# A change to a kernel

A Trainium2 kernel in Tile. Each change is traced through the code before it is run; then its result is given, and at the end why.

## The inputs

From the reference program:

~~~python
D_MODEL = 1024
BATCH = 1
SEQ = 1024
DEPTH = 2
NORM_EPS = 1e-6
GDN_HEADS = 4
GDN_HEAD_DIM = 128
GDN_WIDTH = GDN_HEADS * GDN_HEAD_DIM
GDN_CHUNK = 64
CONV_WIDTH = 4
GDN_COLS = 4 * GDN_WIDTH + 2 * GDN_HEADS
RWKV_HEADS = 8
RWKV_HEAD_DIM = 64
RWKV_WIDTH = RWKV_HEADS * RWKV_HEAD_DIM
DECAY_LORA = 64
AAA_LORA = 64
GATE_LORA = 128
RWKV_COLS = 3 * RWKV_WIDTH + DECAY_LORA + AAA_LORA + GATE_LORA
RWKV_GN_EPS = 64e-5
MIX_WIDTH = GDN_WIDTH + RWKV_WIDTH
LRU_WIDTH = D_MODEL
LRU_BLOCKS = 4
LRU_BLOCK = LRU_WIDTH // LRU_BLOCKS
LRU_C = 8.0
D_FF = -(-8 * D_MODEL // (3 * 256)) * 256
kernel_name = 'hybrid_gdn_rwkv7_rglru_block'
~~~

The reference program's inputs, by name, type and shape:

~~~text
x: float32 [1, 1024, 1024]
c: float32 [1, 1024]
norm_pre: float32 [2, 2, 1024]
norm_post: float32 [2, 2, 1024]
ada_w: float32 [2, 2, 1024, 3072]
ada_b: float32 [2, 2, 3072]
ffn_w_gate: float32 [2, 1024, 2816]
ffn_w_up: float32 [2, 1024, 2816]
ffn_w_down: float32 [2, 2816, 1024]
mix_w_in: float32 [1, 1024, 3848]
mix_w_out: float32 [1, 1024, 1024]
gdn_conv_w: float32 [1, 4, 1536]
gdn_a_log: float32 [1, 4]
gdn_dt_bias: float32 [1, 4]
gdn_norm_w: float32 [1, 128]
rwkv_mu: float32 [1, 1792]
rwkv_w0: float32 [1, 512]
rwkv_w2: float32 [1, 64, 512]
rwkv_a0: float32 [1, 512]
rwkv_a2: float32 [1, 64, 512]
rwkv_g2: float32 [1, 128, 512]
rwkv_k_k: float32 [1, 512]
rwkv_k_a: float32 [1, 512]
rwkv_r_k: float32 [1, 8, 64]
rwkv_ln_w: float32 [1, 512]
rwkv_ln_b: float32 [1, 512]
lru_w_in: float32 [1, 1024, 2048]
lru_conv_w: float32 [1, 4, 1024]
lru_conv_b: float32 [1, 1024]
lru_wa: float32 [1, 4, 256, 256]
lru_ba: float32 [1, 1024]
lru_wx: float32 [1, 4, 256, 256]
lru_bx: float32 [1, 1024]
lru_lambda: float32 [1, 1024]
lru_w_out: float32 [1, 1024, 1024]
~~~

## The kernel

This version passes the check below. Parts that the changes do not touch are left out, as marked.

~~~python
import math
from contextlib import ExitStack
from itertools import chain, cycle
import numpy as np
import concourse.bass as bass
import concourse.tile as tile
from concourse import mybir
from concourse._compat import with_exitstack
F32 = mybir.dt.float32
F32R = mybir.dt.float32r
F16 = mybir.dt.float16
BF16 = mybir.dt.bfloat16
AF = mybir.ActivationFunctionType
ALU = mybir.AluOpType
PSUM = bass.MemoryType.PSUM
DRAM = bass.MemoryType.DRAM
T, D, DFF = 1024, 1024, 2816
KD = D // 128
NF = DFF // 128
NORM_EPS = 1e-6
GN_EPS = 64e-5
EXPM05 = math.exp(-0.5)
PEK = (1, 3, 5, 7)
MIX0 = 12
FIRST_BG = 2
DEEP_F = 10
COUNTS = ((33, 24, 13), (25, 28, 25))
F_BANKS = ("mm", "mm", "es", "sb", "sa", "sa", "sa", "sb")
M_BANKS = ("mm", "mm", "es", "sa", "mm", "mm", "es", "sa")
G_TAGS = ("p",) * 6 + ("s1",) * 4 + ("cy",) * 6 + ("ar",) * 2 + ("s2",) * 2 + ("e",) * 2
RSCALE = 1024.0
NC32 = 832
G_LEVELS = 7
R_LEVELS = 6
NC16 = 128 + 64 + G_LEVELS * 128 + R_LEVELS * 64 + 512
def make_constants():
    p = np.arange(128)[:, None]
    f = np.arange(128)[None, :]
    f64 = np.arange(64)[None, :]
    q = p % 64
    ident = (p == f)
# ... lines 42 to 47 left out
    reset = np.broadcast_to(np.arange(512)[None, :] % 64 != 0, (128, 512))
    parts = [ident, ones, blk, incl, below, bk, i64]
    lev = [ident, i64]
    for n in range(G_LEVELS):
        s = 1 << n
        lev.append((p // (2 * s) == f // (2 * s)) & ((p // s) % 2 == 1) & ((f // s) % 2 == 0))
    for n in range(R_LEVELS):
        s = 1 << n
        lev.append((q // (2 * s) == f64 // (2 * s)) & ((f64 // s) % 2 == 1) & ((q // s) % 2 == 0))
    return np.concatenate([np.asarray(a, np.float32) for a in parts + lev + [reset]], 1)
class Block:
    def __init__(self, ctx, tc, a, out):
        self.ctx, self.tc, self.nc, self.a, self.out = ctx, tc, tc.nc, a, out
        self.n = 0
        self.run()
    def nm(self, s):
        self.n += 1
        return f"{s}_{self.n}"
    def pool(self, name, space=None):
        if space is None:
            return self.ctx.enter_context(self.tc.tile_pool(name=name, bufs=1))
        return self.ctx.enter_context(self.tc.tile_pool(name=name, bufs=1, space=space))
    def t(self, tag, shape, dt=F32, bufs=None):
        return self.pools[tag][0].tile(list(shape), dt, name=self.nm(tag), tag=tag, bufs=bufs or self.pools[tag][1])
    def tags(self, pool, **bufs):
        for k, b in bufs.items():
            self.pools[k] = (pool, b)
    def mm(self, out, lhsT, rhs, start=True, stop=True):
        self.nc.tensor.matmul(out, lhsT=lhsT, rhs=rhs, start=start, stop=stop)
    def tr(self, out, in_, n=128):
        self.nc.tensor.transpose(out, in_, self.ident[:n, :n])
    def act(self, out, in_, func, bias=0.0, scale=1.0, accum_out=None):
        if accum_out is not None:
            return self.nc.scalar.activation(out, in_, func, bias=bias, scale=scale, accum_out=accum_out)
        return self.nc.scalar.activation(out, in_, func, bias=bias, scale=scale)
    def split(self, full, tag, eng=None):
        hi, lo = self.pair(tag)
        self.nc.vector.tensor_copy(hi, full)
        (eng or self.nc.vector).tensor_tensor(lo, full, hi, ALU.subtract)
        return hi, lo
    def rsqrt(self, ps, scale, eps_col, tag="e"):
        n = ps.shape[-1]
        s = self.t(tag, [128, n])
        self.act(s, ps, AF.Identity, bias=eps_col, scale=scale)
        y = self.t(tag, [128, n])
        self.act(y, s, AF.Abs_reciprocal_sqrt)
        q = self.t(tag, [128, n])
        self.act(q, y, AF.Square)
        self.nc.vector.scalar_tensor_tensor(s, s, -0.5, q, ALU.mult, ALU.mult)
        self.nc.vector.scalar_tensor_tensor(q, s, 1.5, y, ALU.add, ALU.mult)
        return q
    def load_w(self, w, c0, nk=KD, n=128, tag=None):
        nc = self.nc
        step = 512 // n
        out = []
        for k0 in range(0, nk, step):
            m = min(step, nk - k0)
            wf = self.t(next(self.wtags), [128, step, n])[:, :m]
            nc.sync.dma_start(wf, w[k0 * 128:(k0 + m) * 128, c0:c0 + n].rearrange("(k p) c -> p k c", p=128))
            wh = self.t(tag or "wh", [128, step, n], F32R)[:, :m]
            wl = self.t(tag or "wl", [128, step, n], F32R)[:, :m]
            nc.scalar.copy(wh, wf)
            (nc.gpsimd if self.pool_lo and (self.pool_lo > 1 or k0) else nc.vector).tensor_tensor(wl, wf, wh, ALU.subtract)
            out += [(wh[:, k], wl[:, k]) for k in range(m)]
        return out
    def now(self, steps):
        while True:
            try:
                next(steps)
            except StopIteration as e:
                return e.value
    def together(self, tasks):
        done = [0] * len(tasks)
        left = list(range(len(tasks)))
        out = [None] * len(tasks)
        while left:
            j = min(left, key=lambda j: done[j] / tasks[j][1])
            try:
                next(tasks[j][0])
                done[j] += 1
            except StopIteration as e:
                out[j] = e.value
                left.remove(j)
        return out
    def gemm_fm(self, ps, w, xs):
        self.now(self.gemm_steps(ps, w, xs))
    def gemm_steps(self, ps, w, xs):
        nk = len(xs)
        for k in range(nk):
            (wh, wl), (xh, xl) = w[k], xs[k]
            self.mm(ps, wh, xh, start=(k == 0), stop=False)
            self.mm(ps, wh, xl, start=False, stop=False)
            self.mm(ps, wl, xh, start=False, stop=(k == nk - 1))
            yield
    def run(self):
        nc, a = self.nc, self.a
        self.pools = {}
        self.bg = iter(())
        self.abufs = iter(())
        self.wtags = cycle(("wf",))
        self.pool_lo = False
        self.c = self.pool("const")
        main = self.pool("main")
        self.tags(main, wf=2, wh=3, wl=3, ht=16, yx=9, sm1=6, ss=8, e=8, jk=1)
        psum = self.pool("psum", PSUM)
        self.tags(psum, mm=2, es=1, sa=3, sb=2)
        x1, x2, x3, mT = [self.dram(n) for n in ("x1", "x2", "x3", "mT")]
        with ExitStack() as self.ctx:
            self.tags(self.pool("start"), a0=6, k0=12, k1=1, wab=1)
            E = mybir.EngineType
            with self.tc.manual_schedule(engines={E.DVE, E.PE}):
                hs, AB, others = self.start()
            others()
            self.setup_constants()
            self.mixer_params(a["mix_w_in"][0])
        with ExitStack() as self.ctx:
            self.tags(self.pool("work"), p=12, ar=2, s1=8, cy=12, s2=4, st=2, gb=2, ad=4)
            rest = self.ctx
            with ExitStack() as self.ctx:
                self.tags(self.pool("mix"), lv=2, h16=5, ch=4, sg=2, gp=4, egc=3, **{f"S{i}": 1 for i in range(8)})
                hs, AB, late = self.mixer(a["x"][0], x1, mT, hs, AB)
            self.ctx = rest
            self.tags(self.pool("deep"), wd=6)
            self.layers(hs, AB, x1, x2, x3, late)
    def deepen(self):
        self.abufs = cycle((self.g2, self.w2a2, self.k16v))
        self.wtags = cycle(("wf",) * 2 + ("wd",) * 6)
    def pair(self, tag):
        if tag == "ar":
            u = self.t(tag, [128, 2, 512], F32R)
            return u[:, 0], u[:, 1]
        return self.t(tag, [128, 512], F32R), self.t(tag, [128, 512], F32R)
    def tick(self, n=1):
        for _ in range(n):
            next(self.bg, None)
    def drain(self):
        for _ in self.bg:
            pass
    def dram(self, name):
        return self.ctx.enter_context(self.tc.tile_pool(name="d" + name, bufs=1, space=DRAM)).tile([T, D], F32, name=name)
    def setup_constants(self):
        nc, a, c = self.nc, self.a, self.c
        k16 = c.tile([128, NC16], F16, name="k16")
        for j in range(0, NC16, 512):
            n = min(512, NC16 - j)
            st = self.t("k0", [128, 512])
            nc.sync.dma_start(st[:, :n], a["consts"][:, NC32 + j:NC32 + j + n])
            nc.vector.tensor_copy(k16[:, j:j + n], st[:, :n])
        self.id16 = k16[:, 0:128]
        self.k16v = k16[:, 0:1024].bitcast(F32)
        self.i64h = k16[:, 128:192]
        self.glev = [k16[:, 192 + 128 * n:320 + 128 * n] for n in range(G_LEVELS)]
        o = 192 + 128 * G_LEVELS
        self.reset = k16[:, NC16 - 512:]
        self.rlev = [k16[:, o + 64 * n:o + 64 * n + 64] for n in range(R_LEVELS)]
    def setup_columns(self):
        nc, a, c = self.nc, self.a, self.c
        rows = lambda ap, pat, **kw: ap.rearrange(pat, **kw)
        kt = self.t("k1", [128, 384])
        nc.sync.dma_start(kt, a["consts"][:, 128:512])
        k32 = c.tile([128, 448], F32, name="k32")
        nc.sync.dma_start(k32[:, 0:128], a["consts"][:, 0:128])
        nc.sync.dma_start(k32[:, 128:448], a["consts"][:, 512:NC32])
        kr = c.tile([128, 384], F32R, name="kr")
        nc.vector.tensor_copy(kr, kt)
# ... lines 213 to 215 left out
        ks = c.tile([128, 192], F32, name="ks")
        nc.gpsimd.tensor_scalar(ks[:, 0:128], self.ident, RSCALE, 0.0, ALU.mult, ALU.add)
        nc.gpsimd.tensor_scalar(ks[:, 128:192], self.i64, RSCALE, 0.0, ALU.mult, ALU.add)
        self.idents, self.i64s = ks[:, 0:128], ks[:, 128:192]
        dv = c.tile([128, 48], F32, name="dv")
        nc.vector.memset(dv[:, 40:48], -0.5)
        self.mhalf = dv[:, 40:48]
        cc = self.t("k0", [128, 128])
        nc.sync.dma_start(cc[0:8], a["c"].rearrange("o (k p) -> (o k) p", p=128))
        pcc = self.t("mm", [128, 512])
        self.tr(pcc[:, 0:8], cc[0:8], 8)
        sc = c.tile([128, 8], F32, name="sc")
        self.act(sc, pcc[:, 0:8], AF.Silu)
        self.sc = sc
        s1 = self.t("k0", [128, 128])
        nc.sync.dma_start(s1[0:32], rows(a["norm_pre"], "l s (k p) -> (l s k) p", p=128))
        nc.sync.dma_start(s1[32:128], rows(a["ada_b"], "l s (k p) -> (l s k) p", p=128))
        small = []
        s2 = self.t("k0", [128, 128])
        spec = [("rwkv_mu", "o (k p) -> (o k) p", 14), ("rwkv_w0", "o (k p) -> (o k) p", 4),
                ("rwkv_a0", "o (k p) -> (o k) p", 4), ("rwkv_k_k", "o (k p) -> (o k) p", 4),
# ... lines 237 to 241 left out
        for name, pat, n in spec:
            src = a[name].rearrange("o (k h) d -> (o k) (h d)", h=2) if pat is None else rows(a[name], pat, p=128)
            small.append((s2[r:r + n], src))
            off[name] = r
            r += n
        s3 = self.t("k0", [128, 128])
        r3 = 0
        off3 = {}
        for name in ("lru_conv_b", "lru_ba", "lru_bx", "lru_lambda"):
            small.append((s3[r3:r3 + 8], rows(a[name], "o (k p) -> (o k) p", p=128)))
            off3[name] = r3
            r3 += 8
        cols = c.tile([128, 288], F32, name="cols")
        pc = self.t("mm", [128, 512])
        self.pre = lambda l, s: cols[:, (2 * l + s) * 8:(2 * l + s) * 8 + 8]
        self.adab = lambda l, s: cols[:, 32 + (2 * l + s) * 24:32 + (2 * l + s) * 24 + 24]
        self.eps = {}
        for i, v in enumerate((4 * NORM_EPS, 512 * NORM_EPS ** 2, NORM_EPS, GN_EPS)):
            nc.vector.memset(dv[:, 32 + i:33 + i], v)
            self.eps[v] = dv[:, 32 + i:33 + i]
        def first():
            self.tr(pc[:, 0:128], s1)
            nc.vector.tensor_copy(cols[:, 0:128], pc[:, 0:128])
# ... lines 265 to 298 left out
    def softplus(self, x, n):
        nc = self.nc
        y = self.t("sm1", [128, n])
        self.act(y, x, AF.Abs)
        self.act(y, y, AF.Exp, scale=-1.0)
        l = self.softplus_rest(y, n)
        nc.vector.scalar_tensor_tensor(l, x, 0.0, l, ALU.max, ALU.add)
        return l
    def start(self):
        nc = self.nc
        first, others, small = self.setup_columns()
        ab = self.c.tile([128, 24], F32, name="ab00")
        A, B = ab[:, 16:24], ab[:, 0:8]
        xs, ss = [], []
        x = self.a["x"][0]
        def squares(t):
            xs.append(self.load_x(x, t))
            ss.append(self.t("sm1", [128, 2]))
            for j in range(2):
                self.square_sum(xs[t][j], ss[t][:, j:j + 1])
        def scaled(t):
            r = self.rstd(ss[t])
            for u in xs[t]:
                self.act(u, u, AF.Copy, scale=r)
# ... lines 323 to 327 left out
        accs, pts, sums, hs = {}, {}, {}, []
        def add(cb, k0):
            if k0 == 0:
                accs[cb] = self.t("k0", [128, 512]), self.t("k0", [128, 512]), self.t("sa", [128, 512])
# ... lines 332 to 344 left out
        def total(cb):
            acc, row, _ = accs.pop(cb)
            sums[cb] = self.ada_total(acc, row)
        def put(cb):
            self.ada_put(ab, sums.pop(cb), cb, 0, 0)
        def turn(k):
            pts[k] = self.turned_x(xs, k, ("mm", "sb"))
        def finish(ks):
            for k in ks:
                full = self.modulated(pts.pop(k), A, B, k)
                hs.append(self.split(full, "ht", nc.gpsimd if k % 2 else None))
# ... lines 356 to 379 left out
    def ada_add(self, acc, st, k):
        if k == 0:
            self.nc.vector.tensor_scalar(acc, st, self.sc[:, 0:1], 0.0, ALU.mult, ALU.add)
        else:
            self.nc.vector.scalar_tensor_tensor(acc, st, self.sc[:, k:k + 1], acc, ALU.mult, ALU.add)
    def ada_total(self, acc, row=None):
        ps = self.t("es", [128, 512])
        for m in range(4):
            sl = slice(m * 128, (m + 1) * 128)
            self.mm(ps[:, m:m + 1], acc[:, sl], self.ones[:, 0:1], stop=row is None)
            if row is not None:
                self.mm(ps[:, m:m + 1], row[0:1, sl], self.ones[0:1, 0:1], start=False)
        return ps
    def ada_put(self, ab, ps, cb, l, s):
        nc = self.nc
        nb = self.adab(l, s)
        nc.vector.tensor_tensor(ab[:, cb * 4:cb * 4 + 4], ps[:, 0:4], nb[:, cb * 4:cb * 4 + 4], ALU.add)
        if cb in (2, 3):
            o = 4 * cb - 8
            nc.vector.scalar_tensor_tensor(ab[:, 16 + o:20 + o], ab[:, 8 + o:12 + o], 1.0, self.pre(l, s)[:, o:o + 4], ALU.add, ALU.mult)
    def ada_steps(self, l, s, tag, blocks, res, gtag):
        nc, a = self.nc, self.a
        w = a["ada_w"][l, s]
        if 0 in blocks:
            ab = self.c.tile([128, 24], F32, name=f"ab{l}{s}")
        res["G"] = []
        for cb in blocks:
            acc = self.t(tag, [128, 512])
            for k in range(KD):
                st = next(self.abufs, None)
                if st is None:
                    st = self.t(tag, [128, 512])
                nc.sync.dma_start(st, w[k * 128:(k + 1) * 128, cb * 512:(cb + 1) * 512])
                self.ada_add(acc, st, k)
                yield
            if cb < 4:
                self.ada_put(ab, self.ada_total(acc), cb, l, s)
                if cb == 3:
                    res["A"], res["B"] = ab[:, 16:24], ab[:, 0:8]
            else:
                ps = self.t("es", [128, 512])
                o = (cb - 4) * 512
                br = self.t(tag, [128, 512])
                nc.sync.dma_start(br[0:1], a["ada_b"][l, s:s + 1, 2048 + o:2560 + o])
                nc.vector.tensor_tensor(acc[0:1], acc[0:1], br[0:1], ALU.add)
                self.mm(ps, self.ones, acc)
                wp = self.t(tag, [128, 512])
                nc.sync.dma_start(wp, a["norm_post"][l, s, o:o + 512].partition_broadcast(128))
                g = self.t(gtag, [128, 512])
                nc.vector.tensor_tensor(g, ps, wp, ALU.mult)
                res["G"].append(g)
            yield
    def load_x(self, x, t, tag="yx"):
        out = []
        for j in range(2):
            u = self.t(tag, [128, 512])
            self.nc.sync.dma_start(u, x[t * 128:(t + 1) * 128, j * 512:(j + 1) * 512])
            out.append(u)
        return out
    def rstd(self, ss):
        nc = self.nc
        r = self.t("sm1", [128, 1])
        nc.vector.tensor_tensor(r, ss[:, 0:1], ss[:, 1:2], ALU.add)
        nc.vector.tensor_scalar(r, r, 1.0 / D, NORM_EPS, ALU.mult, ALU.add)
        nc.gpsimd.tensor_tensor(r, r, self.mhalf[:, 0:1], ALU.pow)
        return r
    def square_sum(self, x, col):
        self.act(self.t("jk", [128, 512], BF16), x, AF.Square, accum_out=col)
    def normed(self, x, h):
        nc = self.nc
        xs = []
        for t in range(4):
            u = self.load_x(x, 4 * h + t)
            ss = self.t("sm1", [128, 2])
            for j in range(2):
                self.square_sum(u[j], ss[:, j:j + 1])
            r = self.rstd(ss)
            for j in range(2):
                nc.vector.tensor_scalar(u[j], u[j], r, 0.0, ALU.mult, ALU.add)
            xs.append(u)
        return xs
    def turned_x(self, xs, k, banks=("mm",)):
        ps = self.t(banks[k % len(banks)], [128, 512])
        for t in range(4):
            self.tr(ps[:, t * 128:(t + 1) * 128], xs[t][k // 4][:, (k % 4) * 128:(k % 4) * 128 + 128])
        return ps
    def modulated(self, ps, A, B, k):
        full = self.t("e", [128, 512])
        self.act(full, ps, AF.Identity, bias=B[:, k:k + 1], scale=A[:, k:k + 1])
        return full
    def to_h(self, xs, A, B):
        return [self.split(self.modulated(self.turned_x(xs, k), A, B, k), "ht") for k in range(KD)]
    def prenorm(self, x, h, A, B):
        return self.to_h(self.normed(x, h), A, B)
    def down(self, lhs, w, h, x_in, x_out, Gb, banks, xtag="yx", last=False, aside=None):
        nc = self.nc
        nk = w.shape[0] // 128
        ss = [self.t("ss", [128, 2]) for _ in range(4)]
        ys = [[None, None] for _ in range(4)]
        xs = None
        def prod(ps, g, w, t, k):
            (gh, gl), (wh, wl) = g, w
            sl = slice(t * 128, (t + 1) * 128)
            self.mm(ps, gh[:, sl], wh, start=(k == 0), stop=False)
            self.mm(ps, gh[:, sl], wl, start=False, stop=False)
            self.mm(ps, gl[:, sl], wh, start=False, stop=(k == nk - 1))
        def scaled(t, half):
            self.square_sum(ps[t], ss[t][:, half:half + 1])
            y = self.t("yx", [128, 512])
            nc.vector.tensor_tensor(y, ps[t], Gb[half], ALU.mult)
            ys[t][half] = y
        def finish(t):
            r = self.rstd(ss[t])
            xt = xs[t] if xs else self.load_x(x_in, 4 * h + t)
            for j in range(2):
                nc.vector.scalar_tensor_tensor(xt[j], ys[t][j], r, xt[j], ALU.mult, ALU.add)
                nc.sync.dma_start(x_out[(4 * h + t) * 128:(4 * h + t + 1) * 128, j * 512:(j + 1) * 512], xt[j])
        for half in range(2):
            ps = [self.t(banks[4 * half + t], [128, 512]) for t in range(4)]
            tail = []
            for k in range(nk):
                g = lhs(k)
                self.tick()
                if aside and half == 0 and k == nk // 2:
                    aside()
                in_tail = last and half == 1 and k >= nk - 7
                wp, = self.load_w(w[k * 128:(k + 1) * 128], half * 512, 1, 512, "ht" if in_tail else None)
                if in_tail:
                    tail.append((k, g, wp))
                else:
                    for t in range(4):
                        prod(ps[t], g, wp, t, k)
                if half == 1 and xtag != "yx" and k == min(nk - 1, 8):
                    xs = [self.load_x(x_in, 4 * h + t, xtag) for t in range(4)]
            for t in range(4):
                for k, g, wp in tail:
                    prod(ps[t], g, wp, t, k)
                scaled(t, half)
                if tail:
                    finish(t)
        if not last:
            for t in range(4):
                finish(t)
    def ffn(self, l, h, hs):
        nc, a = self.nc, self.a
        gs = []
        for f in range(NF):
            pg = self.t("mm", [128, 512])
            self.gemm_fm(pg, self.load_w(a["ffn_w_gate"][l], 128 * f), hs)
            pu = self.t("sa", [128, 512])
            self.gemm_fm(pu, self.load_w(a["ffn_w_up"][l], 128 * f), hs)
            g = self.t("e", [128, 512])
            self.act(g, pg, AF.Silu)
            nc.vector.tensor_tensor(g, pu, g, ALU.mult)
            gs.append(self.split(g, G_TAGS[f]))
            self.tick()
            if l == h == 0 and f == DEEP_F:
                self.deepen()
        return gs, a["ffn_w_down"][l]
    def lru(self, h, hs):
        nc, a = self.nc, self.a
        tt, stt, ts = nc.vector.tensor_tensor, nc.vector.scalar_tensor_tensor, nc.vector.tensor_scalar
        w = a["lru_w_in"][0]
        col = self.col
        E = lambda: self.t("e", [128, 512])
        if h == 0:
            n = self.t("sm1", [128, 8])
            ts(n, col["lru_lambda"], -1.0, 0.0, ALU.mult, ALU.add)
            sp = self.softplus(n, 8)
            self.cp = self.c.tile([128, 32], F32, name="cp")
            ts(self.cp[:, 0:8], sp, -4.0, 0.0, ALU.mult, ALU.add)
            ts(self.cp[:, 8:16], sp, -2.0, 0.0, ALU.mult, ALU.add)
            ts(self.cp[:, 16:24], col["lru_ba"], 0.5, 0.0, ALU.mult, ALU.add)
            ts(self.cp[:, 24:32], col["lru_bx"], 0.5, 0.0, ALU.mult, ALU.add)
            self.carry = self.c.tile([128, 8], F32, name="carry")
        def branch(b):
            out = []
            for m in (2 * b, 2 * b + 1):
                ps = self.now(self.proj(w, 1024 + 128 * m, hs))
                cv = self.with_tail(ps, m, h)
                y = self.conv(ps, cv, lambda j: col["lru_conv_w"][:, 8 * j + m:8 * j + m + 1], col["lru_conv_b"][:, m:m + 1], "cy")
                out.append((y, self.split(y, "s1")))
            return out
        ys = []
        nxt = branch(0)
        for b in range(4):
            xb, xp = zip(*nxt)
            if b < 3:
                nxt = branch(b + 1)
            ms = (2 * b, 2 * b + 1)
            rs, gs = [], []
            wb = [self.load_w(a[wn][0, b], 0, 2, 256) for wn in ("lru_wa", "lru_wx")]
            for i, m in enumerate(ms):
                for out, wn, o2 in ((rs, wb[0], 16), (gs, wb[1], 24)):
                    ps = self.t("sa", [128, 512])
                    self.gemm_fm(ps, [(x[:, 128 * i:128 * i + 128], y[:, 128 * i:128 * i + 128]) for x, y in wn], xp)
                    o = E()
                    self.act(o, ps, AF.Tanh, scale=0.5, bias=self.cp[:, o2 + m:o2 + m + 1])
                    out.append(o)
            zs = []
            for i, m in enumerate(ms):
                z = self.t("cy", [128, 512])
                ps = self.now(self.proj(w, 128 * m, hs))
                self.act(z, ps, AF.Square, scale=0.044715 ** 0.5)
                stt(z, z, 1.0, ps, ALU.add, ALU.mult)
                self.act(z, z, AF.Tanh, scale=(2 / math.pi) ** 0.5)
                stt(z, z, 1.0, ps, ALU.add, ALU.mult)
                zs.append(z)
            for i, m in enumerate(ms):
                stt(xb[i], gs[i], 1.0, xb[i], ALU.add, ALU.mult)
                self.act(gs[i], rs[i], AF.Exp, scale=self.cp[:, m:m + 1], bias=self.cp[:, m:m + 1])
                self.act(rs[i], rs[i], AF.Tanh, scale=self.cp[:, 8 + m:9 + m], bias=self.cp[:, 8 + m:9 + m])
            for r, g in zip(rs, gs):
                stt(r, g, 1.0, r, ALU.add, ALU.mult)
                stt(g, r, 2.0, r, ALU.add, ALU.mult)
                self.act(g, g, AF.Sqrt, scale=-1.0)
            for i, m in enumerate(ms):
                r, g = rs[i], gs[i]
                stt(xb[i], xb[i], 0.5, g, ALU.mult, ALU.mult)
                ts(r, r, 1.0, 0.0, ALU.add, ALU.add)
                nc.vector.tensor_tensor_scan(g, r, xb[i], 0.0 if h == 0 else self.carry[:, m:m + 1], ALU.mult, ALU.add)
                if h == 0:
                    nc.vector.tensor_copy(self.carry[:, m:m + 1], g[:, 511:512])
                stt(g, g, 0.5, zs[i], ALU.mult, ALU.mult)
                ys.append(self.split(g, "p" if m < 6 else "ar"))
        return ys, a["lru_w_out"][0]
    def layers(self, hs, AB, x1, x2, x3, late):
        out = self.out[0]
        subs = [(lambda h, hs: self.ffn(0, h, hs), x1, x2), (self.lru, x2, x3), (lambda h, hs: self.ffn(1, h, hs), x3, out)]
        ids = [(0, 1), (1, 0), (1, 1)]
        res = [dict() for _ in subs]
        for n, (body, x_in, x_out) in enumerate(subs):
            if n == 0:
                self.bg = chain(self.ada_steps(0, 1, "ad", (4, 5), res[0], "st"), self.ada_steps(1, 0, "ad", range(6), res[1], "gb"))
            else:
                self.bg = self.ada_steps(*ids[n + 1], "ad", range(6), res[n + 1], "st") if n + 1 < len(subs) else iter(())
            for h in range(2):
                self.pool_lo = n == 1
                gs, wd = body(h, hs)
                self.pool_lo = False
                nxt = []
                def aside():
                    if h == 0:
                        nxt.append(self.prenorm(x_in, 1, *AB))
                    elif n + 1 < len(subs):
                        self.drain()
                        nxt.append((res[n + 1]["A"], res[n + 1]["B"]))
                        nxt.append(self.prenorm(x_out, 0, *nxt[0]))
                if h == 0:
                    late()
                self.down(lambda k: gs[k], wd, h, x_in, x_out, res[n]["G"], F_BANKS[4:] + F_BANKS[:4],
                          "p", n + 1 == len(subs) and h == 1, aside)
                late = lambda: None
                if nxt:
                    hs = nxt[-1]
                    if h:
                        AB = nxt[0]
    def mixer(self, x, x_out, mT, hs, AB):
        nc, a, c = self.nc, self.a, self.c
        w = a["mix_w_in"][0]
        self.tails = c.tile([128, 26, 3], F32, name="tails")
        r0, r1 = {}, {}
        self.bg = chain(self.ada_steps(0, 0, "ad", (4, 5), r0, "gb"), self.ada_steps(0, 1, "ad", range(4), r1, None))
        self.S = {}
        self.pool_lo = 2
        groups = [(h, i) for h in range(2) for i in (0, 4, 1, 5, 2, 6, 3, 7)]
        one, two = {}, {}
        half = {}
        def inputs(n, hs):
            h, i = groups[n]
            if i == 0:
                if h:
                    hs = self.prenorm(x, h, *AB)
                self.hs = hs
                half["sc"] = self.gdn_scalars(hs, "mm" if h else "sa")
                yield
            if i < 4:
                return (yield from self.gdn(w, hs, half["sc"], i, h))
            if i == 4:
                half["lora"] = yield from self.rwkv_lora(w, hs, h)
            return (yield from self.rwkv(w, hs, *half["lora"], i - 4, h))
        def second(n, steps):
            h, i = groups[n]
            o = yield from steps
            nc.sync.dma_start(mT[i * 128:(i + 1) * 128, h * 512:(h + 1) * 512], o)
        self.hs = hs
        bg, self.bg = self.bg, iter(())
        for n in range(len(groups) + 2):
            if n == FIRST_BG:
                self.bg = bg
            if n == len(groups):
                self.drain()
                AB = r1["A"], r1["B"]
                hs = self.prenorm(x_out, 0, *AB)
            if n == MIX0:
                while len(r0["G"]) < 2:
                    self.tick()
                self.mix_out(0, x, x_out, mT, r0["G"], M_BANKS)
            tasks, kinds = [], []
            if n >= 2:
                kind = groups[n - 2][1] >= 4
                tasks.append((second(n - 2, two.pop(n - 2)()), COUNTS[kind][2]))
                kinds.append(2)
            if 1 <= n <= len(groups):
                kind = groups[n - 1][1] >= 4
                tasks.append((one.pop(n - 1)(), COUNTS[kind][1]))
                kinds.append(1)
            if n < len(groups):
                kind = groups[n][1] >= 4
                tasks.append((inputs(n, self.hs), COUNTS[kind][0]))
                kinds.append(0)
            for kind, res in zip(kinds, self.together(tasks)):
                if kind == 1:
                    two[n - 1] = res
                elif kind == 0:
                    one[n] = res
        self.pool_lo = False
        return hs, AB, lambda: self.mix_out(1, x, x_out, mT, r0["G"], F_BANKS)
    def mix_out(self, h, x, x_out, mT, Gb, banks):
        nc = self.nc
        kept = {}
        def lhs(k):
            if k not in kept:
                u = self.t("yx" if h and k < 2 else "e", [128, 512])
                nc.sync.dma_start(u, mT[k * 128:(k + 1) * 128, h * 512:(h + 1) * 512])
                if h == 0:
                    return self.split(u, "p")
                kept[k] = self.split(u, "ht" if k > 1 else "yx")
            return kept[k]
        self.down(lhs, self.a["mix_w_out"][0], h, x, x_out, Gb, banks)
    def mixer_params(self, w):
        nc, a, c = self.nc, self.a, self.c
        g2 = c.tile([128, 512], F32, name="g2")
        nc.sync.dma_start(g2, a["rwkv_g2"][0])
        w2a2 = c.tile([128, 512], F32, name="w2a2")
        nc.sync.dma_start(w2a2[0:64], a["rwkv_w2"][0])
        nc.sync.dma_start(w2a2[64:128], a["rwkv_a2"][0])
        wab = self.t("wab", [128, KD, 8])
        nc.sync.dma_start(wab, w[:, 2048:2056].rearrange("(k p) c -> p k c", p=128))
        wabr = c.tile([128, 2, KD, 8], F32R, name="wabr")
        nc.vector.tensor_copy(wabr[:, 0], wab)
        nc.vector.tensor_tensor(wabr[:, 1], wab, wabr[:, 0], ALU.subtract)
        hd = c.tile([128, 16], F32, name="hd")
        nc.sync.dma_start(hd[:, 0:4], a["gdn_a_log"][0].partition_broadcast(128))
        nc.sync.dma_start(hd[:, 4:8], a["gdn_dt_bias"][0].partition_broadcast(128))
        self.act(hd[:, 8:12], hd[:, 0:4], AF.Exp)
        self.g2, self.w2a2, self.wabr, self.hd = g2, w2a2, wabr, hd
    def with_tail(self, ps, idx, h):
        nc = self.nc
        cv = self.t("e", [128, 515])
        if h == 0:
            nc.vector.memset(cv[:, 0:3], 0.0)
        else:
            nc.vector.tensor_copy(cv[:, 0:3], self.tails[:, idx, :])
        self.act(cv[:, 3:515], ps, AF.Copy)
        if h == 0:
            nc.vector.tensor_copy(self.tails[:, idx, :], cv[:, 512:515])
        return cv
    def proj(self, w, c0, hs):
        ps = self.t("mm", [128, 512])
        yield from self.gemm_steps(ps, self.load_w(w, c0), hs)
        self.tick()
        return ps
    def conv(self, ps, cv, wcol, bias=0.0, tag="e"):
        nc = self.nc
        y = self.t(tag, [128, 512])
        self.act(y, ps, AF.Identity, scale=wcol(3), bias=bias)
        for j in range(3):
            nc.vector.scalar_tensor_tensor(y, cv[:, j:j + 512], wcol(j), y, ALU.mult, ALU.add)
        return y
    def head_sum(self, x, mat, scale=1.0, tag="e", bank="es", more=None):
        q = self.t(tag, [128, 512])
        self.act(q, x, AF.Square, scale=scale)
        if more is not None:
            self.nc.vector.tensor_tensor(q, q, more, ALU.add)
        ps = self.t(bank, [128, 512])
        self.mm(ps, mat, q)
        return ps
    def gdn_scalars(self, hs, bank="mm"):
        nc = self.nc
        ps = self.t(bank, [128, 512])
        wh, wl = self.wabr[:, 0], self.wabr[:, 1]
        for k in range(KD):
            self.mm(ps[0:8], wh[:, k], hs[k][0], start=(k == 0), stop=False)
            self.mm(ps[0:8], wh[:, k], hs[k][1], start=False, stop=False)
            self.mm(ps[0:8], wl[:, k], hs[k][0], start=False, stop=(k == KD - 1))
        ab = self.t("e", [128, 512])
        nc.vector.tensor_copy(ab[0:8], ps[0:8])
        pt = self.t("es", [128, 512])
        for t in range(4):
            self.tr(pt[:, t * 8:t * 8 + 8], ab[0:8, t * 128:(t + 1) * 128], 8)
# ... lines 771 to 780 left out
        pg = self.t("es", [128, 512])
# ... lines 782 to 791 left out
    def gdn(self, w, hs, sc, i, h):
        q = yield from self.gdn_inputs(w, hs, i, h)
        gp = self.gp
        def first():
            c = yield from self.gdn_first(q, sc, gp, i)
            return lambda: self.gdn_second(q, sc, c, i, h)
        return first
# ... lines 799 to 817 left out
        ps = (yield from self.proj(w, 1536 + 128 * i, hs))
        th = self.t("e", [128, 512])
        self.act(th, ps, AF.Tanh, scale=0.5)
        z = self.t("e", [128, 512])
        self.act(z, ps, AF.Identity, scale=self.hnw)
# ... lines 823 to 826 left out
    def inverse(self, lev, nlev, first, one16, one32, ones, prod, shape, turn):
        nc = self.nc
        pv = lambda ps: ps.rearrange("p (c n) -> p c n", n=shape[2])
        X = Z = None
        for n in range(nlev):
# ... lines 832 to 838 left out
            if n == 0:
                prod(pw, lv, None)
                yield
                X = self.t("h16", shape, F16)
                nc.vector.tensor_tensor(X, one16, pv(pw), ALU.subtract)
                Z = self.t("h16", shape, F16)
# ... lines 845 to 848 left out
            Y = self.t("h16", shape, F16)
# ... lines 850 to 855 left out
            X = self.t(("s1" if turn else "cy") if last else "h16", shape, F32 if last else F16)
# ... lines 857 to 860 left out
            Z = self.t("h16", shape, F16)
# ... lines 862 to 865 left out
        R = self.t("h16", shape, F16)
# ... lines 867 to 869 left out
        pd = self.t("sa", [128, 512])
# ... lines 871 to 877 left out
    def gdn_first(self, q, sc, gp, i):
# ... lines 879 to 903 left out
        def prod(ps, x, y):
            for t in range(4):
                self.mm(tl(ps, t), x[:, t], self.id16 if y is None else y[:, t])
        Z = yield from self.inverse(self.glev, G_LEVELS, e, bc(self.id16), bc(self.ident), bc(self.idents), prod, S4, False)
# ... lines 908 to 914 left out
        pb = bank()
# ... lines 916 to 942 left out
    def gdn_second(self, q, sc, carry, i, h):
# ... lines 944 to 949 left out
        if h == 0:
            S = self.t(f"S{i}", [128, 128])
            nc.vector.memset(S, 0.0)
            self.S[i] = S
        for t in range(4):
            S = self.S[i]
# ... lines 956 to 978 left out
    def shifted(self, ps, idx, j, h, tag):
        nc = self.nc
        cv = self.with_tail(ps, idx, h)
        y = self.t(tag, [128, 512])
        self.act(y, ps, AF.Identity, scale=self.omu[:, j:j + 1])
        nc.vector.scalar_tensor_tensor(y, cv[:, 2:514], self.col["rwkv_mu"][:, j:j + 1], y, ALU.mult, ALU.add)
        return y
    def rwkv_lora(self, w, hs, h):
        nc = self.nc
        wdad = self.shifted((yield from self.proj(w, 2056 + 1536, hs)), 24, 12, h, "st")
        self.act(wdad[0:64], wdad[0:64], AF.Tanh)
        sgd = self.shifted((yield from self.proj(w, 2056 + 1664, hs)), 25, 13, h, "st")
        self.act(sgd, sgd, AF.Tanh, scale=0.5)
        nc.vector.tensor_scalar(sgd, sgd, 0.5, 0.5, ALU.mult, ALU.add)
        return sgd, wdad
    def rwkv_inputs(self, w, hs, sgd, wdad, p, h):
        nc = self.nc
        tt, stt, ts = nc.vector.tensor_tensor, nc.vector.scalar_tensor_tensor, nc.vector.tensor_scalar
# ... lines 997 to 999 left out
        E = lambda: self.t("e", [128, 512])
# ... lines 1001 to 1004 left out
        pa = self.t("es", [128, 512])
        self.mm(pa, self.w2a2[64:128, sl], wdad[64:128])
        ta = E()
        self.act(ta, pa, AF.Tanh, scale=0.5, bias=cl(self.ha0))
        ts(lw, lw, -0.5 * EXPM05, -0.5 * EXPM05, ALU.mult, ALU.add)
        G = E()
# ... lines 1011 to 1014 left out
        self.act(G, G, AF.Exp, scale=-1.0)
# ... lines 1016 to 1021 left out
        ar = self.t("ar", [128, 8, 2, 64])
# ... lines 1023 to 1035 left out
        pb = self.t("es", [128, 512])
# ... lines 1037 to 1041 left out
    def rwkv(self, w, hs, sgd, wdad, p, h):
        q = yield from self.rwkv_inputs(w, hs, sgd, wdad, p, h)
        def first():
            c = yield from self.rwkv_first(q)
            return lambda: self.rwkv_second(q, c, sgd, p, h)
        return first
    def rwkv_first(self, q):
        nc = self.nc
        ar, bt, kt, v, bo, egc = q
# ... lines 1051 to 1055 left out
        def each(ps, f, g, n=64):
            for c in range(8):
                for j in hh:
                    self.mm(ps[j, c * n:c * n + n], f(j, c), g(j, c))
# ... lines 1060 to 1072 left out
        def turned(x, tag):
            ps = bank()
            for i in range(4):
                self.tr(ps[:, i * 128:i * 128 + 128], x[:, i * 128:i * 128 + 128])
            yield
            y = self.t(tag, S8)
            yv, pv = y.rearrange("p (i e) n -> p i e n", e=2), ps.rearrange("p (i h n) -> p i h n", h=2, n=64)
            for e in (0, 1):
                for h in (0, 1):
                    nc.scalar.copy(yv[hh[h], :, e], pv[hh[e], :, h])
            return y
        ab, abq = yield from masked(bt, ("s1", "cy"))
        def prod(ps, x, y):
            each(ps, lambda j, c: x[j, c], (lambda j, c: self.i64h[j]) if y is None else (lambda j, c: y[j, c]))
        Z = yield from self.inverse(self.rlev, R_LEVELS, ab, bc(self.i64h), bc(self.i64), bc(self.i64s), prod, S8, True)
# ... lines 1088 to 1090 left out
        pu = bank()
# ... lines 1092 to 1095 left out
        py = bank()
# ... lines 1097 to 1107 left out
    def rwkv_second(self, q, carry, sgd, p, h):
        nc = self.nc
        ar, bt, kt, v, bo, egc = q
# ... lines 1111 to 1115 left out
        if h == 0:
            S = self.t(f"S{key}", [128, 64])
            nc.vector.memset(S, 0.0)
            self.S[key] = S
        for c in range(8):
            S = self.S[key]
# ... lines 1122 to 1155 left out
        pg = self.t("sb", [128, 512])
# ... lines 1157 to 1159 left out
INS = ["x", "c", "norm_pre", "norm_post", "ada_w", "ada_b", "ffn_w_gate", "ffn_w_up", "ffn_w_down",
# ... lines 1161 to 1164 left out
@with_exitstack
def block_kernel(ctx, tc, ins, out):
    Block(ctx, tc, ins, out)
def kernel(**inputs):
# ... lines 1169 to 1172 left out
    for name in INS + ["consts"]:
        arr = np.ascontiguousarray(make_constants() if name == "consts" else inputs[name])
        arrays[f"in_{name}_dram"] = arr
        aps[name] = nc.dram_tensor(f"in_{name}_dram", arr.shape, mybir.dt.from_np(arr.dtype), kind="ExternalInput").ap()
    out = nc.dram_tensor("out_0_dram", (1, T, D), F32, kind="ExternalOutput").ap()
# ... lines 1178 to 1182 left out
~~~

## The check

Each version is built for the chip and then run in the instruction-level simulator with its race detector on. The run must end, and the outputs must be finite and agree with the reference within bounds. A version can fail by a data race, a semaphore race, a deadlock, NaN or inf, wrong values, a read of memory that it has not written, or a refusal by the build. The simulator fills memory that was never written with NaN and refuses most reads of bytes that still belong to an earlier tile. Tile gives a tile its slot at its first write; tiles of one tag take their slots in the order in which the code first writes them, while other ready work may be reordered; a deadlock over slots is found when the kernel is built.

## Change 1, to the kernel above

~~~diff
--- before.py
+++ after.py
@@ -23,7 +23,7 @@
 PEK = (1, 3, 5, 7)
 MIX0 = 12
 FIRST_BG = 2
-DEEP_F = 10
+AHEAD = 6
 COUNTS = ((33, 24, 13), (25, 28, 25))
 F_BANKS = ("mm", "mm", "es", "sb", "sa", "sa", "sa", "sb")
 M_BANKS = ("mm", "mm", "es", "sa", "mm", "mm", "es", "sa")
@@ -152,6 +152,7 @@
         psum = self.pool("psum", PSUM)
         self.tags(psum, mm=2, es=1, sa=3, sb=2)
         x1, x2, x3, mT = [self.dram(n) for n in ("x1", "x2", "x3", "mT")]
+        self.gd = self.dram("gd", 2 * NF * 2 * 128, 512)
         with ExitStack() as self.ctx:
             self.tags(self.pool("start"), a0=6, k0=12, k1=1, wab=1)
             E = mybir.EngineType
@@ -183,8 +184,8 @@
     def drain(self):
         for _ in self.bg:
             pass
-    def dram(self, name):
-        return self.ctx.enter_context(self.tc.tile_pool(name="d" + name, bufs=1, space=DRAM)).tile([T, D], F32, name=name)
+    def dram(self, name, n=T, m=D):
+        return self.ctx.enter_context(self.tc.tile_pool(name="d" + name, bufs=1, space=DRAM)).tile([n, m], F32, name=name)
     def setup_constants(self):
         nc, a, c = self.nc, self.a, self.c
         k16 = c.tile([128, NC16], F16, name="k16")
@@ -498,7 +499,7 @@
             ps = [self.t(banks[4 * half + t], [128, 512]) for t in range(4)]
             tail = []
             for k in range(nk):
-                g = lhs(k)
+                g = lhs(k, half)
                 self.tick()
                 if aside and half == 0 and k == nk // 2:
                     aside()
@@ -520,22 +521,130 @@
         if not last:
             for t in range(4):
                 finish(t)
-    def ffn(self, l, h, hs):
+    def ffn(self, l, hs, x_in, AB):
         nc, a = self.nc, self.a
-        gs = []
+        tt = nc.vector.tensor_tensor
+        E = lambda: self.t("e", [128, 512])
+        Y = lambda: self.t("yx", [128, 512])
+        f32 = lambda x: x.bitcast(F32)
+        flat = lambda x: x.rearrange("p k c -> p (k c)")
+        b11, b21 = hs[:4], hs[4:]
+        b22, t1, t2, t3, t4 = ([] for _ in range(5))
+        raw, kept = {}, {}
+        def parts(full, eng=None):
+            wh = self.t("wh", [128, 4, 128], F32R)
+            wl = self.t("wl", [128, 4, 128], F32R)
+            nc.scalar.copy(flat(wh), full)
+            (eng or nc.vector).tensor_tensor(flat(wl), full, flat(wh), ALU.subtract)
+            return wh, wl
+        def product(ps, w, xs, start, stop):
+            wh, wl = w
+            for k in range(4):
+                xh, xl = xs[k]
+                self.mm(ps, wh[:, k], xh, start=start and k == 0, stop=False)
+                self.mm(ps, wh[:, k], xl, start=False, stop=False)
+                self.mm(ps, wl[:, k], xh, start=False, stop=stop and k == 3)
+        def fetch(name, f):
+            w = a[name][l]
+            out = []
+            for k0 in (0, 4):
+                t = self.t(next(self.wtags), [128, 4, 128])
+                nc.sync.dma_start(t, w[k0 * 128:(k0 + 4) * 128, 128 * f:128 * f + 128].rearrange("(k p) c -> p k c", p=128))
+                out.append(flat(t))
+            return out
+        def first(f):
+            raw[f] = a11, a12 = fetch("ffn_w_gate", f)
+            pa = self.t("mm", [128, 512])
+            product(pa, parts(a11, nc.gpsimd), b11, True, True)
+            c1 = E()
+            nc.scalar.copy(c1, pa)
+            product(pa, parts(a12, nc.gpsimd), b21, False, True)
+            s0 = E()
+            self.act(s0, pa, AF.Silu)
+            kept[f] = c1, s0
+        def operands():
+            xs = self.normed(x_in, 1)
+            tags = iter(("p",) * 12 + ("s1",) * 8 + ("cy",) * 12 + ("s2",) * 4 + ("ar",) * 2)
+            def split(full, n):
+                hi, lo = self.pair(next(tags)) if n == "ar" else (self.t(next(tags), [128, 512], F32R) for _ in range(2))
+                nc.scalar.copy(hi, full)
+                return hi, lo
+            for k in range(4):
+                v12 = self.modulated(self.turned_x(xs, k), *AB, k)
+                v22 = self.modulated(self.turned_x(xs, k + 4), *AB, k + 4)
+                (h1, l1), (h2, l2) = b11[k], b21[k]
+                d1 = E()
+                tt(d1, v12, f32(h1), ALU.subtract)
+                tt(d1, d1, f32(l1), ALU.subtract)
+                tt(v12, v22, v12, ALU.subtract)
+                d2 = E()
+                tt(d2, v22, d1, ALU.subtract)
+                for full, out in ((d1, t1), (d2, t2), (v12, t3), (v22, b22), (None, t4)):
+                    if full is None:
+                        tt(d2, f32(h2), d2, ALU.subtract)
+                        tt(d2, d2, f32(l2), ALU.add)
+                        full = d2
+                    if out is t4 and k > 1:
+                        hi, lo = self.pair("ar")
+                    else:
+                        hi, lo = self.t(next(tags), [128, 512], F32R), self.t(next(tags), [128, 512], F32R)
+                    nc.scalar.copy(hi, full)
+                    (nc.gpsimd if out in (t3, b22) else nc.vector).tensor_tensor(lo, full, hi, ALU.subtract)
+                    out.append((hi, lo))
+        def second(f):
+            a11, a12 = raw[f]
+            a21, a22 = fetch("ffn_w_up", f)
+            s1, s2, s3, s4 = E(), E(), E(), E()
+            nc.gpsimd.tensor_tensor(s1, a21, a22, ALU.add)
+            tt(s2, s1, a11, ALU.subtract)
+            nc.gpsimd.tensor_tensor(s3, a11, a21, ALU.subtract)
+            tt(s4, a12, s2, ALU.subtract)
+            c1, s0 = kept[f]
+            pb = self.t("es", [128, 512])
+            product(pb, parts(s2), t2, True, True)
+            u2 = Y()
+            tt(u2, pb, c1, ALU.add)
+            pd = self.t("sb", [128, 512])
+            product(pd, parts(s1), t1, True, True)
+            pc = self.t("sa", [128, 512])
+            product(pc, parts(s3), t3, True, True)
+            u3 = Y()
+            tt(u3, pc, u2, ALU.add)
+            tt(u3, pd, u3, ALU.add)
+            kept[f] = s0, s4, a22, u2, u3, pc, pd
+        def third(f):
+            s0, s4, a22, u2, u3, pc, pd = kept.pop(f)
+            product(pd, parts(s4), b22, False, True)
+            y = Y()
+            tt(y, pd, u2, ALU.add)
+            self.act(y, y, AF.Silu)
+            tt(u3, u3, y, ALU.mult)
+            product(pc, parts(a22, nc.gpsimd), t4, False, True)
+            tt(u2, pc, u2, ALU.add)
+            tt(u2, u2, s0, ALU.mult)
+            for h, g in ((1, u3), (0, u2)):
+                hi, lo = self.pair("yx")
+                nc.scalar.copy(hi, g)
+                tt(lo, g, hi, ALU.subtract)
+                for n, x in enumerate((hi, lo)):
+                    nc.sync.dma_start(self.gpart(h, f, n), f32(x))
+        first(0)
+        operands()
+        first(1)
         for f in range(NF):
-            pg = self.t("mm", [128, 512])
-            self.gemm_fm(pg, self.load_w(a["ffn_w_gate"][l], 128 * f), hs)
-            pu = self.t("sa", [128, 512])
-            self.gemm_fm(pu, self.load_w(a["ffn_w_up"][l], 128 * f), hs)
-            g = self.t("e", [128, 512])
-            self.act(g, pg, AF.Silu)
-            nc.vector.tensor_tensor(g, pu, g, ALU.mult)
-            gs.append(self.split(g, G_TAGS[f]))
+            second(f)
+            if f + 2 < NF:
+                first(f + 2)
+            third(f)
             self.tick()
-            if l == h == 0 and f == DEEP_F:
-                self.deepen()
-        return gs, a["ffn_w_down"][l]
+    def gpart(self, h, f, n):
+        r = ((h * NF + f) * 2 + n) * 128
+        return self.gd[r:r + 128]
+    def load_g(self, h, f):
+        hi, lo = self.pair(G_TAGS[f])
+        for n, x in enumerate((hi, lo)):
+            self.nc.sync.dma_start(x.bitcast(F32), self.gpart(h, f, n))
+        return hi, lo
     def lru(self, h, hs):
         nc, a = self.nc, self.a
         tt, stt, ts = nc.vector.tensor_tensor, nc.vector.scalar_tensor_tensor, nc.vector.tensor_scalar
@@ -605,31 +714,50 @@
         return ys, a["lru_w_out"][0]
     def layers(self, hs, AB, x1, x2, x3, late):
         out = self.out[0]
-        subs = [(lambda h, hs: self.ffn(0, h, hs), x1, x2), (self.lru, x2, x3), (lambda h, hs: self.ffn(1, h, hs), x3, out)]
+        subs = [(0, x1, x2), (None, x2, x3), (1, x3, out)]
         ids = [(0, 1), (1, 0), (1, 1)]
         res = [dict() for _ in subs]
-        for n, (body, x_in, x_out) in enumerate(subs):
+        for n, (l, x_in, x_out) in enumerate(subs):
             if n == 0:
                 self.bg = chain(self.ada_steps(0, 1, "ad", (4, 5), res[0], "st"), self.ada_steps(1, 0, "ad", range(6), res[1], "gb"))
+                late()
+                self.deepen()
             else:
                 self.bg = self.ada_steps(*ids[n + 1], "ad", range(6), res[n + 1], "st") if n + 1 < len(subs) else iter(())
+            gs = {}
+            if l is not None:
+                self.ffn(l, hs, x_in, AB)
             for h in range(2):
-                self.pool_lo = n == 1
-                gs, wd = body(h, hs)
-                self.pool_lo = False
+                if l is None:
+                    self.pool_lo = True
+                    ys, w = self.lru(h, hs)
+                    self.pool_lo = False
+                    lhs = lambda k, half: ys[k]
+                else:
+                    w = self.a["ffn_w_down"][l]
+                    for f in range(AHEAD if h == 0 else 0):
+                        gs[0, f] = self.load_g(0, f)
+                    def lhs(k, half):
+                        if half == 0 and h == 0 and k + AHEAD < NF:
+                            gs[0, k + AHEAD] = self.load_g(0, k + AHEAD)
+                        g = gs[h, k]
+                        if half == 1 and h == 0 and k >= 2:
+                            gs[1, k - 2] = self.load_g(1, k - 2)
+                        return g
+                    if h == 1:
+                        for f in (NF - 2, NF - 1):
+                            gs[1, f] = self.load_g(1, f)
                 nxt = []
                 def aside():
                     if h == 0:
-                        nxt.append(self.prenorm(x_in, 1, *AB))
+                        if l is None:
+                            nxt.append(self.prenorm(x_in, 1, *AB))
                     elif n + 1 < len(subs):
                         self.drain()
                         nxt.append((res[n + 1]["A"], res[n + 1]["B"]))
                         nxt.append(self.prenorm(x_out, 0, *nxt[0]))
-                if h == 0:
-                    late()
-                self.down(lambda k: gs[k], wd, h, x_in, x_out, res[n]["G"], F_BANKS[4:] + F_BANKS[:4],
-                          "p", n + 1 == len(subs) and h == 1, aside)
-                late = lambda: None
+                self.down(lhs, w, h, x_in, x_out, res[n]["G"], F_BANKS[4:] + F_BANKS[:4],
+                          "p" if l is None else "yx", n + 1 == len(subs) and h == 1, aside)
                 if nxt:
                     hs = nxt[-1]
                     if h:
@@ -698,7 +826,7 @@
     def mix_out(self, h, x, x_out, mT, Gb, banks):
         nc = self.nc
         kept = {}
-        def lhs(k):
+        def lhs(k, half):
             if k not in kept:
                 u = self.t("yx" if h and k < 2 else "e", [128, 512])
                 nc.sync.dma_start(u, mT[k * 128:(k + 1) * 128, h * 512:(h + 1) * 512])
~~~

### Trace

1. Hunks in order.
   - Constants: `DEEP_F` goes, `AHEAD = 6` comes.
   - `run`: a DRAM tile `gd` of 2·22·2·128 = 11264 rows by 512, F32.
   - `dram`: shape arguments `n`, `m`.
   - `down`: `lhs(k)` becomes `lhs(k, half)`.
   - `ffn`: rewritten for both token halves with seven products. It uses tags `wh`, `wl`, `e`, `yx`, `p`, `s1`, `cy`, `s2`, `ar`, `wf`/`wd` and banks `mm`, `es`, `sa`, `sb`. `gpart` and `load_g` are new.
   - `layers`: `late()` and `deepen()` now run before `ffn`; half 1's `prenorm` is kept only for the LRU; loads of `gd` are scheduled in `lhs`.
   - `mix_out`: its `lhs` gains `half`; its tags are unchanged.

2. `gd` indices. `r = ((h * NF + f) * 2 + n) * 128`: the first is 0; the last is ((22+21)·2+1)·128 = 11136, and 11136+128 = 11264. In bounds. `third` writes (1,f) and (0,f) for every f from 0 to 21, both parts, before any `load_g` in program order. Closed.

3. Algebra of `ffn`. Let A be gate/up by K halves and B be K halves by token halves. `s1`=A21+A22, `s2`=s1−A11, `s3`=A11−A21, `s4`=A12−s2. `d1`=B12−B11, `d2`=B22−d1, `v12`=B22−B12. The last entry, `tt(d2, f32(h2), d2, ALU.subtract)` then plus `l2`, is B21−T2.
   `pa` gives A11·B11, copied to `c1`, then A12·B21 is added: gate of half 0. `u2`=P1+s2·T2. `u3`=`pc`+`u2`+`pd` is up of half 1. `pd` plus s4·b22 plus `u2` is gate of half 1. `pc` plus A22·(B21−T2), plus `u2`, is up of half 0. The stores `((1, u3), (0, u2))` match. The algebra closes.

4. Does adding to `pa` after `stop=True` lose the first product? The Trainium skill's PSUM page says `last_mm` behaves as flags 0 and the bits stay set until the next `first_mm` over that bank. The added product has `start=False`, so it accumulates. Each tile has its own bank, and `pc` (`sa`) and `pd` (`sb`) are untouched by `first(f + 2)`, which uses `mm`. Closed.

5. Operand slots in `operands`. Per k, four operands take two tagged tiles each, 32 in all; `t4` for k=0,1 adds 4, making 36. The iterator offers 12+8+12+4 = 36 before its `ar` entries. For k=2,3 `self.pair("ar")` takes two `ar` tiles, and `ar=2`. The inner helper `split` is never called. Exact fit.

6. `e` slots. After `first(0)`, two are held. `operands` adds four per k, freed in turn. `first(1)` makes four held, and `second(0)` adds `s1..s4`: eight, the limit. `c1(0)`, `s1`, `s2`, `s3` go before `first(2)` needs two. At f=1, after `third(0)` frees `s0` and `s4`, again 4+4 = 8. At f=21 no further `first` runs. `yx`: `normed` holds 8 of 9; later `u2`, `u3`, `y` and pairs stay below 9. Closed.

7. Weights. `deepen` gives a cycle of two `wf` and six `wd`. `first(0)` takes both `wf`; `first(1)`, `second(0)` and `first(2)` take six `wd`; `second(1)` takes `wf`, free once `second(0)` has used `raw[0]`. `first(3)` takes two `wd` tiles; by then those of `raw[1]` are used up in `second(1)`. Closed.

8. Early `late()` and the background. `late` ticks 2·8 = 16 times. The chain's first part takes 18 ticks, so the `gb` tiles of `res[1]`, first written about 60 ticks in, do not meet `late`'s reads of `r0["G"]`. `deepen` hands `g2`, `w2a2` and `k16v` over after the mixer's code has been written out, so tracked dependencies cover the reuse.

9. What is live when `late()` runs? In `mixer`, at `n == len(groups)`: `hs = self.prenorm(x_out, 0, *AB)`. That ends in `to_h`, which does `self.split(..., "ht") ... for k in range(KD)`; `pair("ht")` makes two tiles, so 8·2 = 16. `run` has `ht=16`. All sixteen slots hold `hs`, which `mixer` returns to `layers`.

10. What does `late()` ask for? It is `self.mix_out(1, ...)`, whose `lhs` has `kept[k] = self.split(u, "ht" if k > 1 else "yx")`. At k=0 and k=1 the pairs come from `yx`. At k=2 two `ht` tiles are wanted, and by k=7 twelve. Before the change `gs, wd = body(h, hs)` came first, so the readers of `hs` in half 0 were ahead of `late()`. Now `late()` comes first, and `self.ffn(l, hs, x_in, AB)` follows it.

11. Could the scheduler free `hs` by moving `ffn` work ahead? Its readers are `product(pa, parts(a11, nc.gpsimd), b11, ...)` and the `b21` product, once for each of 22 f, plus `operands`.
   - `parts` takes `wh`/`wl` tiles, bufs 3. `late`'s `down` takes one pair per k through `load_w`. The pairs for k=2,3,4 can occupy all three slots, and they are released only by products needing `kept[2]`, `kept[3]`, `kept[4]`. Tiles of a tag are first written in code order, so the `wh` tiles of `first(0)` come after all of `late`'s.
   - Independently, `operands` calls `self.normed(x_in, 1)`, which reads rows 512 to 1023 of `x1`. `finish` in `late`'s `down` writes those rows, after `kept[7]`.
   - `operands` also reads every `b11` and `b21` entry: `f32(h1)`, `f32(l1)`, `f32(h2)`, `f32(l2)`. No `hs` tile is released before those reads.

12. The loop closes. `kept[2]` needs an `ht` slot. Every `ht` slot waits for `operands` and later products. `operands` waits for `x1` rows that `late` writes. `late` waits for `kept[2]`. No ordering of the other engines' ready work breaks it, since the data dependency through `x1` is real.

13. Could another hunk loosen it? The `mix_out` hunk alters only the signature; `ht=16` is not in the diff, and `deepen` adds only `wd`. The first `late` half does not finish k=2 by any other route. The cycle stands.

14. Remaining places. In `down` at h=0, `gs[1, k - 2]` is loaded after `gs[0, k]` has been fetched; the tag of `G_TAGS[k - 2]` frees its slot once product k−2 of half 1 has finished. The pairs for 20 and 21 are loaded before h=1. `load_g` writes F32 views of F32R tiles with values already rounded before storage. GpSimd's new operands are SBUF only (among them `a21`, `s3`, weight tiles), and each VectorE sum has at most one PSUM input. None of these yields an earlier fault on the printed lines.

15. Weighing. The seven-product arithmetic, `gd` bounds, operand slots and bank use hold. The moved `late()` asks for `ht` slots whose holders cannot be released until `late()` has finished. That is certain on every schedule and would be met while the build allocates slots. The forecast is a deadlock.

Verdict before the run: it deadlocks (chance of passing: 4 in 100).

### Result

The version deadlocked.

~~~text
DeadlockException: Deadlock detected!
Tile es_2887_12842 (needed by I-12846, InstMatmult from kernel.py::76) is waiting for a slot of tag 'es' of pool 'psum' (bufs=1); all of that tag's slots are held by es_2816_12603.
Tile ht_2834_12662 (needed by I-12664, InstTensorCopy from kernel.py::85) is waiting for a slot of tag 'ht' of pool 'main' (bufs=16); all of that tag's slots are held by ht_2645_11763, ht_2646_11764, ht_2649_11774, ht_2650_11775, ht_2653_11785, ht_2654_11786, ht_2657_11796, ht_2658_11797, ht_2661_11807, ht_2662_11808, ht_2665_11818, ht_2666_11819, ht_2669_11829, ht_2670_11830, ht_2673_11840, ht_2674_11841.
Tile wd_3099_13618 (needed by I-13619, InstDMACopy from kernel.py::552) is waiting for a slot of tag 'wd' of pool 'deep' (bufs=6); all of that tag's slots are held by wd_3038_13348, wd_3039_13350, wd_3047_13389, wd_3048_13391, wd_3064_13457, wd_3065_13459.
Tile wf_2872_12804 (needed by I-12805, InstDMACopy from kernel.py::106) is waiting for a slot of tag 'wf' of pool 'main' (bufs=2); all of that tag's slots are held by wf_2858_12750, wf_2865_12777.
Tile wh_2859_12752 (needed by I-12754, InstTensorCopy from kernel.py::109) is waiting for a slot of tag 'wh' of pool 'main' (bufs=3); all of that tag's slots are held by wh_2838_12671, wh_2845_12698, wh_2852_12725.
Tile ad_3156_13878 (needed by I-13880, InstTensorScalarPtr from kernel.py::383) is waiting for a slot of tag 'ad' of pool 'work' (bufs=4); all of that tag's slots are held by ad_2821_12611, ad_2889_12847, ad_2894_12869, ad_3119_13714.
If the tiles on a line above must be live at the same time, raise bufs= for their tag or give some of them another tag.
  line 1306, in kernel: with tile.TileContext(nc) as tc:
~~~

## Trying a fix

Steps 9 to 12 found it. `ht_2834_12662` is the first `ht` tile of `kept[2]` in the moved `late()`. Its 16 holders, `ht_2645_11763` to `ht_2674_11841`, are the eight `hs` pairs. The twelve `p` slots are idle there and fit the six kept pairs.

~~~diff
--- before.py
+++ after.py
@@ -833,5 +833,5 @@
                 if h == 0:
                     return self.split(u, "p")
-                kept[k] = self.split(u, "ht" if k > 1 else "yx")
+                kept[k] = self.split(u, "p" if k > 1 else "yx")
             return kept[k]
         self.down(lhs, self.a["mix_w_out"][0], h, x, x_out, Gb, banks)
~~~

Six pairs fill `p=12` exactly, and half 1 of `late()` frees them before `operands` writes its own `p` tiles. The cycle through `x1` is gone. Counts of `e`, `wf`, `wd`, `yx` and the banks fit in both `ffn` calls, and the weight cycle starts `ffn` 1 at position 0 again. What remains is values: the seven products' rounding, and F32 transfers of F32R halves, neither yet run. Chance of passing: 80 in 100.

The patched version stopped with an error in the simulator.

~~~text
RuntimeError: I-13108: start=False matmul into mm_2945_13085 outside an open accumulation group in that PSUM bank (none started, already stopped, or the data belongs to another group): missing start=True?
~~~

### A second try, on top of the first

The slot deadlock is gone, and the run now meets a fault it hid. Step 4 argued from the chip's bits alone. `first` calls `product(pa, ..., b11, True, True)`, which closes the group in the `mm` bank with `stop=True`; `product(pa, ..., b21, False, True)` then begins with `start=False`. That is the "already stopped" case for `mm_2945_13085` at `I-13108`. The same slip stands twice in `third`, on `pd` with `b22` and on `pc` with `t4`. Here each product gets its own group, and the sums it joined in PSUM are made elsewhere. Leaving the groups open would also put reads inside them. So `s0` adds `c1`; `v` keeps `u2` plus the first `pd`; `u2` takes in the first `pc` after `v` has read it; `third` adds only the fresh products.

~~~diff
--- before.py
+++ after.py
@@ -559,7 +559,8 @@
             c1 = E()
             nc.scalar.copy(c1, pa)
-            product(pa, parts(a12, nc.gpsimd), b21, False, True)
+            product(pa, parts(a12, nc.gpsimd), b21, True, True)
             s0 = E()
-            self.act(s0, pa, AF.Silu)
+            tt(s0, pa, c1, ALU.add)
+            self.act(s0, s0, AF.Silu)
             kept[f] = c1, s0
         def operands():
@@ -607,18 +608,19 @@
             pd = self.t("sb", [128, 512])
             product(pd, parts(s1), t1, True, True)
+            v = Y()
+            tt(v, pd, u2, ALU.add)
             pc = self.t("sa", [128, 512])
             product(pc, parts(s3), t3, True, True)
             u3 = Y()
-            tt(u3, pc, u2, ALU.add)
-            tt(u3, pd, u3, ALU.add)
-            kept[f] = s0, s4, a22, u2, u3, pc, pd
+            tt(u3, pc, v, ALU.add)
+            tt(u2, pc, u2, ALU.add)
+            kept[f] = s0, s4, a22, u2, u3, v, pc, pd
         def third(f):
-            s0, s4, a22, u2, u3, pc, pd = kept.pop(f)
-            product(pd, parts(s4), b22, False, True)
-            y = Y()
-            tt(y, pd, u2, ALU.add)
+            s0, s4, a22, u2, u3, y, pc, pd = kept.pop(f)
+            product(pd, parts(s4), b22, True, True)
+            tt(y, pd, y, ALU.add)
             self.act(y, y, AF.Silu)
             tt(u3, u3, y, ALU.mult)
-            product(pc, parts(a22, nc.gpsimd), t4, False, True)
+            product(pc, parts(a22, nc.gpsimd), t4, True, True)
             tt(u2, pc, u2, ALU.add)
             tt(u2, u2, s0, ALU.mult)
~~~

Every `product` now opens and closes its own group, so the refusal cannot recur in `ffn`. The second product into a tile overwrites it only after the tracked reads of the first. `v` replaces `y`, so `yx` peaks at seven of nine; `e` stays at eight, and no sum reads two PSUM tiles. The algebra is that of step 3. The risk left is the bounds on the values after the seven products, and the `gd` transfers. Chance of passing: 82 in 100.

The patched version passed the check.

The run confirms that both refusals are gone and the values stay within bounds, though the patched version was not run on a chip. The `p` tag cures the deadlock; no run tested each sum's hunk alone. Given up: joining products in PSUM, at two more VectorE additions per f. `stop=False` on the first products, with reads inside open groups, is untried. "`yx` peaks at seven of nine" holds only for the loop: `normed` in `operands` holds eight.

## Why change 1 failed

A call may be moved ahead of the readers of live tiles only if its own tiles fit beside them, or if those readers can finish without its output and without slots that come behind its own blocked tiles. The first half of the rule comes from the code's slot counts, the second from the rows of `x1` that `finish` writes and from the three `wh` slots, which `late()` takes ahead of `first(0)`. Before the change, half 0's body had read `hs` ahead of `late()`.

The second fault has its own rule: for the check, a matmul with `start=False`, issued as `mm` issues it here, must fall inside a group that is still open. It comes from the simulator's refusal. `gemm_steps` kept to it, since it sets `stop` only at the last k and its result was read only afterwards. On trn2, by the Trainium skill's PSUM page, the last-matmul flag leaves the bits set, so here only the checker objects. The patch cures the fault for the check by giving each product its own group and adding outside PSUM.

On a chip. The build stops while the instructions are being ordered, so no program exists and nothing reaches a chip.

The trace in hindsight. The forecast was right, and by the real cause; steps 9 to 12 decide it and hold. Steps 10 and 11 agree with the message: six pairs make twelve tiles, and the three `wh` holders come from k=2, 3 and 4, since `load_w` runs after `lhs(k)`.

Step 4 argued rightly from the chip's bits, but closed a point that the check refuses once the deadlock is gone. Step 15's "bank use hold" inherits that gap, and 4 in 100 was a forecast for the first fault alone. The patched version bears out steps 2, 5 and 7, whose lines it keeps; step 3's algebra also stands, with its sums made in SBUF.

To carry over. When a call is moved ahead of the code that reads a set of live tiles, check whether the moved call takes slots of the same tag and whether those readers wait for its output or for slots behind its own. A deadlock at build time can hide faults that only a run shows, so check each `start=False` against the last `stop=True` too.
